# A change to a kernel

A Trainium2 kernel in Tile. Each change is traced through the code before it is run; then its result is given, and at the end why.

## The inputs

From the reference program:

~~~python
D_MODEL = 1024
BATCH = 1
SEQ = 1024
DEPTH = 1
HEAD_DIM = 64
N_HEADS = 4
BRANCH_W = N_HEADS * HEAD_DIM
N_BRANCH = 4
Q_BLOCK = 128
CMP_BLOCK = 32
SEL_BLOCK = 64
SEL_TOPK = 16
NSA_WINDOW = 512
SWA_WINDOW = 128
SWA_KV_HEADS = 2
RET_CHUNK = 128
RMS_EPS = 1e-6
LN_EPS = 1e-5
NEG_INF = -1e30
TINY = 1e-30
FORCED_SCORE = 1e4
IN_WIDTHS = (
    BRANCH_W, 6 * HEAD_DIM, 3 * N_HEADS, BRANCH_W,
    BRANCH_W, SWA_KV_HEADS * HEAD_DIM, SWA_KV_HEADS * HEAD_DIM, BRANCH_W,
    BRANCH_W, BRANCH_W, BRANCH_W, BRANCH_W,
    BRANCH_W, BRANCH_W, BRANCH_W, BRANCH_W,
)
IN_W = sum(IN_WIDTHS)
IN_OFFSETS = tuple(int(v) for v in np.cumsum(IN_WIDTHS)[:-1])
D_MIX = D_MODEL
D_CONF = D_MIX // 4
D_ATT = D_MIX // 4
D_SC = D_MIX // 4
D_POOL = D_MIX - D_CONF - D_ATT - D_SC
N_ATT_HEADS = D_ATT // HEAD_DIM
CONF_KERNEL = 31
SC_KERNEL = 3
POOL_WINDOWS = (2, 4, 8, 16)
N_POOL_GROUPS = len(POOL_WINDOWS)
POOL_GROUP_DIM = D_POOL // N_POOL_GROUPS
D_FF = 4 * D_MODEL
def setup_inputs(seed=0):
    out = dict(first_inputs(seed))
    for name, value in second_inputs(seed + 1).items():
        if name != "x":
            out[name + "_2"] = value
    return out
def setup_inputs(seed=0):
    import zlib
    import numpy as np
    out = dict(_drawn_inputs(seed))
    spreads = {}
    factors = {'b_ada': 3.53,
     'norm_g': 3.641,
     'cmp_pos': 8.0,
     'sink': 200.0,
     'b_forget_2': 8.0,
     'conf_ln_g_2': 3.643,
     'conf_ln_b_2': 21.35,
     'pool_scale_2': 2.775,
     'g_ple_pre_2': 5.764}
    for name, (base, spread) in spreads.items():
        noise = np.random.default_rng([zlib.crc32(name.encode()), seed]).standard_normal(out[name].shape)
        drawn = base * np.exp(spread * noise) if base else spread * noise
        out[name] = jnp.asarray(drawn.astype(out[name].dtype))
    for name, factor in factors.items():
        out[name] = (out[name] * factor).astype(out[name].dtype)
    return out
~~~

## The kernel

This version passes the check below. Parts that the changes do not touch are left out, as marked.

~~~python
from contextlib import ExitStack
import numpy as np
import concourse.bass as bass
import concourse.tile as tile
from concourse import mybir
from concourse._compat import with_exitstack
F32 = mybir.dt.float32
F32R = mybir.dt.float32r
AF = mybir.ActivationFunctionType
ALU = mybir.AluOpType
AX = mybir.AxisListType
PSUM = bass.MemoryType.PSUM
DRAM = bass.MemoryType.DRAM
P = 128
S = 1024
D = 1024
NT = S // P
KC = D // P
NEG = -1e30
# ... lines 20 to 26 stand in the diff
    f = np.float32
    p = np.arange(P)[:, None]
    c = {}
    rel = p + 896 - np.arange(1024)[None, :]
    c["trel"] = np.where(rel >= 0, -rel, NEG)
    rel = p + 512 - np.arange(640)[None, :]
    c["wrel"] = np.where((rel >= 0) & (rel < 512), -rel, NEG)
    rel = p + 128 - np.arange(256)[None, :]
    b = np.where((rel >= 0) & (rel < 128), -rel, NEG)
    c["brel"], c["brel2"] = b[:, :128], b[:, 128:]
    t = (np.arange(NT)[None, :, None] * P + p[:, :, None])
    dist = t - (np.arange(32)[None, None, :] * 32 + 31)
    c["crel"] = np.where(dist >= 0, -dist, NEG).reshape(P, 256)
    lg = np.log(f(1.0) - np.asarray(2.0 ** (-5.0 - np.arange(4)), f)).astype(f)
    i = np.arange(P)
    diff = (i[None, :] - i[:, None]).astype(f)
# ... lines 43 to 46 left out
    c["zeta"] = np.repeat(zeta.T, 64, axis=1)
    c["ident"] = np.eye(P)
# ... lines 49 to 59 left out
    for names in (_C1, _C2):
        a = np.concatenate([np.asarray(c[n], f) for n, _ in names], axis=1)
        assert a.shape == (P, sum(k for _, k in names))
        out.append(np.ascontiguousarray(a, f))
    return out
@with_exitstack
def hybrid_then_mix_kernel(ctx: ExitStack, tc, I, c1, c2, out, dbg=None, upto=99):
    nc = tc.nc
    ve, ac, po, pe, sy = nc.vector, nc.scalar, nc.gpsimd, nc.tensor, nc.sync
    dbg = dbg or {}
    main = ctx.enter_context(tc.tile_pool(name="main", bufs=1))
    ps = ctx.enter_context(tc.tile_pool(name="ps", bufs=1, space=PSUM))
    dram = ctx.enter_context(tc.tile_pool(name="dram", bufs=1, space=DRAM))
    NBLK, NW = _T["NBLK"], _T["NW"]
    uid = [0, 0]
    cur = [main]
    def nm(s):
        uid[0] += 1
        return f"{s}_{uid[0]}"
    def blk(dt=F32, shape=(P, 1024)):
        return main.tile(list(shape), dt, name=nm("blk"), tag="blk", bufs=NBLK)
    def tmp(tag, n, bufs=2, dt=F32):
        return cur[0].tile([P, n], dt, name=nm(tag), tag=tag, bufs=bufs)
    def small(n, tag="sm", bufs=12):
        return main.tile([P, n], F32, name=nm(tag), tag=f"{tag}{n}", bufs=bufs)
    def bank(tag, bufs):
        return ps.tile([P, 512], F32, name=nm(tag), tag=tag, bufs=bufs)
    def mmb():
        return bank("mm", _T["MM"])
    def stb():
        return bank("s", _T["SB"])
    def trb():
        return bank("t", _T["TB"])
    def obk():
        return bank("o", _T["OB"])
    stream_pos = {}
    class stream:
        def __init__(self, name, first):
            self.name = name
            stream_pos.setdefault(name, first)
        def __enter__(self):
            if self.name is None:
# ... lines 102 to 104 left out
        def __exit__(self, *a):
            if self.name is None:
# ... lines 107 to 110 left out
    def pick(key, pattern):
        i = turn.get(key, 0)
        turn[key] = i + 1
        return pattern[i % len(pattern)]
    def copy(dst, src, eng, scale=None):
        if eng == "a":
            return ac.activation(dst, src, AF.Copy, scale=1.0 if scale is None else scale)
        if scale is None:
            return ve.tensor_copy(dst, src)
        return ve.tensor_scalar_mul(dst, src, scale)
    def sub_lo(lo, x, hi, eng="v", scale=1.0):
        if eng == "p":
            po.tensor_tensor(lo, x, hi.bitcast(F32), op=ALU.subtract)
        else:
            ve.scalar_tensor_tensor(out=lo, in0=x, scalar=scale, in1=hi.bitcast(F32), op0=ALU.mult, op1=ALU.subtract)
# ... lines 126 to 136 left out
    def split_w(w, raws, per, n, tag, bufs, hieng, loeng):
        for b, raw in raws:
            hi = main.tile([P, per, n], F32R, name=nm("wh"), tag=tag, bufs=bufs or NW)
            lo = main.tile([P, per, n], F32R, name=nm("wl"), tag=tag, bufs=bufs or NW)
# ... lines 141 to 145 left out
    def load_w(srcs, n, kc=KC, per=None, tag="w", bufs=None, hieng=None, loeng=None, dma=None, order=None):
        per = per or min(kc, 1024 // n)
        w = W()
        w.h, w.l, w.per = {}, {}, per
        raws = []
        order = order or range(kc // per)
        for i, b in enumerate(order):
            raw = main.tile([P, per, n], F32, name=nm("wr"), tag=tag, bufs=bufs or NW)
            for src, c0 in srcs:
                (dma or sy).dma_start(raw[:, :, c0:c0 + src.shape[2]], src[:, b * per:(b + 1) * per, :])
            raws.append((b, raw))
            if len(raws) == _T["SG"] or i == len(order) - 1:
                split_w(w, raws, per, n, tag, bufs, hieng, loeng)
                raws = []
        w.hi = lambda k, c0, c1: w.h[k // per][:, k % per, c0:c1]
        w.lo = lambda k, c0, c1: w.l[k // per][:, k % per, c0:c1]
        return w
    def kview(ap):
        return ap.rearrange("(k p) n -> p k n", p=P)
    class A:
        def __init__(self, nk=KC):
            self.nk = nk
            self.h = [[None] * ((nk + 1) // 2) for _ in range(2)]
            self.l = [[None] * ((nk + 1) // 2) for _ in range(2)]
        def alloc(self, half, kp):
            if self.h[half][kp] is not None:
                return
            self.h[half][kp] = blk(F32R, (P, 2, 512))
            self.l[half][kp] = blk(F32R, (P, 2, 512))
        def hi(self, k, half, c0=0, c1=512):
            return self.h[half][k // 2][:, k % 2, c0:c1]
        def lo(self, k, half, c0=0, c1=512):
            return self.l[half][k // 2][:, k % 2, c0:c1]
    def mm3(dst, items):
        n = len(items)
        for i, (sh, sl, mh, ml) in enumerate(items):
            pe.matmul(dst, sh, mh, start=(i == 0), stop=False)
            pe.matmul(dst, sh, ml, start=False, stop=False)
            last = pe.matmul(dst, sl, mh, start=False, stop=(i == n - 1))
        return last
    pend = []
    def later(n, fn):
        pend.append([n, fn])
    convs = []
    def conv_steps(n):
        for _ in range(n):
# ... lines 192 to 196 left out
    def product_done(last):
        conv_steps(_T["CPP"])
        due = []
        for e in pend:
            e[0] -= 1
            if e[0] <= 0:
                due.append(e)
        for e in due:
            pend.remove(e)
            with tc.issue_after(last.ins):
                e[1]()
    def gemm_T(dst, w, c0, a, half, ks=None):
        return mm3(dst, [(w.hi(k, c0, c0 + P), w.lo(k, c0, c0 + P), a.hi(k, half), a.lo(k, half))
                         for k in (ks or range(a.nk))])
    def gemm_N(dst, a, t, w, c0, c1, ks=None):
        half, o = t // 4, (t % 4) * P
        return mm3(dst, [(a.hi(k, half, o, o + P), a.lo(k, half, o, o + P), w.hi(k, c0, c1), w.lo(k, c0, c1))
                  for k in (ks or range(a.nk))])
    def transpose(dst, src, ident):
        pe.transpose(dst, src, ident)
# ... lines 217 to 220 left out
    ident = C2["ident"]
# ... lines 222 to 227 left out
    for _, ap, o, n in vecs:
# ... lines 229 to 236 left out
    for name, _, _, n in vecs:
        V[name] = cols[:, o:o + n]
        o += n
    def rstd_of(dst, ss, n, eps, m=1):
# ... lines 241 to 243 left out
        ac.activation(scr, src, AF.Square, accum_out=dst)
# ... lines 245 to 249 left out
    cur[0] = start.enter_context(tc.tile_pool(name="st", bufs=1))
# ... lines 251 to 269 left out
    def proj(half, early=False):
        if half not in pin:
# ... lines 272 to 302 left out
    def x_norm(half):
        for t in range(4 * half, 4 * half + 4):
            xt = xin[t]
# ... lines 306 to 311 left out
        for kp in range(4):
# ... lines 313 to 327 left out
        dst = xT[half, kp][:, j, :]
        ac.activation(hT.hi(k, half), src, AF.Identity, scale=a_, bias=s_)
        ve.tensor_scalar(dst, src, a_, s_, op0=ALU.mult, op1=ALU.add)
        sub_lo(hT.lo(k, half), dst, hT.hi(k, half), "vp"[j])
    def x_mod(half, kps):
        for kp in kps:
# ... lines 334 to 336 left out
    def wcols(c0, n=256, **kw):
# ... lines 338 to 342 left out
    ve.scalar_tensor_tensor(out=sc[:], in0=sc[:], scalar=1.0, in1=V["c"], op0=ALU.add, op1=ALU.mult)
# ... lines 344 to 348 left out
    def ada(c0, n, new_u, new_w, dma, side=(), new_t=None):
# ... lines 350 to 370 left out
    def ada_cols(c0):
        us = ada(c0, 256, st_tile("adau", 6, [256]), st_tile("wada", _T["WB"], [4, 256]), load, _T["PEA"], st_tile("adat", 2, [256]))
# ... lines 373 to 390 left out
        elif c in "01" and int(c) < _T["PS"]:
# ... lines 392 to 401 left out
    for kp in range(4):
        if kp in _T["FW"]:
# ... lines 404 to 420 left out
        for q in range(4):
            w, c = first_w[q // 2], q % 2 * P
            for k in (2 * kp, 2 * kp + 1):
                wh, wl, ah, al = w.hi(k, c, c + P), w.lo(k, c, c + P), hT.hi(k, 0), hT.lo(k, 0)
# ... lines 425 to 460 left out
        for half in range(2):
            z_half(a, w, half, evac, ms)
    def z_half(a, w, half, evac, ms=(0, 1)):
        for m in ms:
            b = mmb()
            last = gemm_T(b[:], w, m * P, a, half)
# ... lines 467 to 476 left out
    class Y:
# ... lines 478 to 482 left out
        def hi(self, k, half, c0=0, c1=512):
            return self.h[k][:, half * 512 + c0:half * 512 + c1]
        def lo(self, k, half, c0=0, c1=512):
            return self.l[k][:, half * 512 + c0:half * 512 + c1]
# ... lines 487 to 505 left out
        for _ in range(n):
# ... lines 507 to 509 left out
    def pre(n=1):
        for b_, g in pre_todo[:n]:
            wm = kview(I["w_merge"][0, b_])
            w = load_w([(wm[:, :, g * 256:(g + 1) * 256], 0)], 256)
            for half in range(2):
                for m in range(2):
                    b = mmb()
                    last = gemm_T(b[:], w, m * P, hT, half)
# ... lines 518 to 520 left out
                    d = dram.tile([P, 512], F32, name=nm("pre"), tag=nm("pre"), bufs=1)
# ... lines 522 to 525 left out
    def branch_d():
        qT, kT = [blk(), blk()], [blk(), blk()]
        for half in range(2):
            if half:
# ... lines 530 to 532 left out
                cur[0] = att1.enter_context(tc.tile_pool(name="att1", bufs=1))
# ... lines 534 to 548 left out
        ac.activation(g2, g2, AF.Tanh, scale=0.5)
        ve.tensor_scalar(g2, g2, 0.5, 0.5, op0=ALU.mult, op1=ALU.add)
# ... lines 551 to 578 left out
                    (po if _T["QXP"] else ve).tensor_tensor(qx[:, p * P:(p + 1) * P], qT[p][:, cs], C1["xi"][:, p * P:(p + 1) * P], op=ALU.mult)
# ... lines 580 to 626 left out
    def q_stack(tiles, b, half, scales):
        cs = slice(half * 512, (half + 1) * 512)
        for hh in range(2):
            r, x_ = slice(hh * 64, hh * 64 + 64), slice(64 - hh * 64, 128 - hh * 64)
# ... lines 631 to 637 left out
    def k_stack(kh, kl, b, half):
        cs = slice(half * 512, (half + 1) * 512)
        for hh in range(2):
            r, x_ = slice(hh * 64, hh * 64 + 64), slice(64 - hh * 64, 128 - hh * 64)
# ... lines 642 to 644 left out
    def k_dup(kh, kl, b, half, r):
        cs = slice(half * 512, (half + 1) * 512)
        x_ = slice(64 - r.start, 128 - r.start)
# ... lines 648 to 650 left out
    def scores(qs, kh, kl, i, lo, diag=None):
        n = i - lo + 1
        for c0 in range(0, n, 4):
# ... lines 654 to 658 left out
            last = diag is not None and c0 + w // P == n
# ... lines 660 to 663 left out
    def pv(dst, Pm, n, lo, v, start=True, stop=True):
        for c0 in range(0, n, 4):
# ... lines 666 to 670 left out
            t3 = tp[:, :w * P].rearrange("p (j q) -> p j q", q=P)
# ... lines 672 to 684 left out
    def softmax_pair(i, lo, qs, kh, kl, bias, slopes, heads, sink=None, weight=None, diag=None, new=None, norm=None):
# ... lines 686 to 718 left out
    class Vals:
        def __init__(self, nh, spare=0):
            self.nh = nh
            self.per = 8 // nh
            shape = (P, self.per, nh, 2, 64)
            self.t = [cur[0].tile(list(shape), F32R, name=nm("cst"), tag="cst", bufs=2) if k < spare else blk(F32R, shape)
                      for k in range(NT // self.per)]
        def put(self, t, src, scale):
            d = self.t[t // self.per][:, t % self.per]
            s3 = src.rearrange("p (h c) -> p h c", c=64)
# ... lines 729 to 732 left out
    def to_tokens(vT):
        v = Vals(2)
        for c0 in range(0, NT, 4):
# ... lines 736 to 739 left out
            s3 = tp[:].rearrange("p (h c) -> p h c", c=64)
# ... lines 741 to 746 left out
        for half in range(2):
# ... lines 748 to 764 left out
    def branch_b():
# ... lines 766 to 780 left out
        def tile_of(p, i, qs):
            kh, kl = kd[p]
            o_ = obk()
            lo = max(0, i - 1)
# ... lines 785 to 790 left out
        return attend(y, lambda p: q_pair(908, p), tile_of, _T["FB"])
    def branch_a():
# ... lines 793 to 797 left out
        tp = trb()
# ... lines 799 to 820 left out
        for j, src in enumerate((kc2, vc2)):
# ... lines 822 to 827 left out
        ve.scalar_tensor_tensor(out=h2, in0=t[:64, :64], scalar=1.0, in1=hid[0:64, :64], op0=ALU.add, op1=ALU.mult)
# ... lines 829 to 857 left out
        def tile_of(p, i, qs):
# ... lines 859 to 891 left out
            lo = max(0, i - 4)
# ... lines 893 to 901 left out
        return attend(y, lambda p: q_pair(0, p), tile_of, _T["FA"])
    def branch_c():
# ... lines 904 to 920 left out
        def tile_of(p, i, ops):
# ... lines 922 to 924 left out
            for hh in range(2):
                f = cur[0].tile([P, 1024], F32, name=nm("Pm"), tag="Pm", bufs=_T["PM"])
                be = cur[0].tile([P, 1024], F32, name=nm("Pm"), tag="Pm", bufs=_T["PM"])
                for b, o, wd in scores(qs[hh], kh[hh], kl[hh], i, 0):
                    ac.activation(f[:, o:o + wd], b[:, :wd], AF.Sigmoid, scale=-1.0)
                    ac.activation(be[:, o:o + wd], b[:, :wd], AF.Sigmoid)
                for tl, fv in ((f, 1.0), (be, 0.0)):
                    po.affine_select(out=tl[:, n - P:n], in_=tl[:, n - P:n], pattern=[[-1, P]], compare_op=ALU.is_gt,
                                     fill=fv, base=0, channel_multiplier=1)
                ve.tensor_tensor_scan(out=f[:, n - 1::-1], data0=f[:, n - 1::-1], data1=f[:, n - 1::-1], initial=1.0,
                                      op0=ALU.mult, op1=ALU.min)
                (ve if hh else po).tensor_tensor(be[:, :n - 1], be[:, :n - 1], f[:, 1:n], op=ALU.mult)
                pv(o_[:, hh * 256:(hh + 1) * 256], be, i + 1, 0, v[0].at(2 * p + hh))
            y.put(p, i, o_)
        return attend(y, setup, tile_of, _T["FC"])
    acc_d = [[[dram.tile([P, 512], F32, name=f"acc{b}_{m}_{q}", tag=f"acc{b}_{m}_{q}", bufs=1) for q in range(2)]
              for m in range(KC)] for b in range(3)]
    gT = A()
    def merge(bi, y, step):
        wm = kview(I["w_merge"][0, bi])
        wb = kview(I["w_br"][0, bi])
        wbr = [None]
        def group(g):
            w = None
            if (bi, 2 * g, 0) not in pre_d:
                w = load_w([(wm[:, :, g * 256:(g + 1) * 256], 0)], 256)
            if g % 2 == 0:
                wbr[0] = load_w([(wb[:, :, g * 256:(g + 2) * 256], 0)], 512, kc=2, tag="w")
            for half in range(2):
                for m in range(2):
                    k = 2 * g + m
                    acc = tmp("acc", 512)
                    if step:
                        sy.dma_start(acc[:], acc_d[step - 1][k][half][:])
                    t = tmp("tz", 512)
                    if w is None:
                        sy.dma_start(t[:], pre_d[bi, k, half][:])
                    else:
                        gp = mmb()
                        gemm_T(gp[:], w, m * P, hT, half)
                        with stream(_T["STE"], -10000000):
                            ac.activation(t[:], gp[:], AF.Tanh, scale=0.5)
                    bp = mmb()
                    gemm_T(bp[:], wbr[0], (g % 2) * 256 + m * P, y, half)
                    with stream(_T["STE"], -10000000):
                        if step == 0:
                            ve.scalar_tensor_tensor(out=acc[:], in0=t[:], scalar=1.0, in1=bp[:], op0=ALU.add, op1=ALU.mult)
                        else:
                            ve.scalar_tensor_tensor(out=t[:], in0=t[:], scalar=1.0, in1=bp[:], op0=ALU.add, op1=ALU.mult)
                            po.tensor_tensor(acc[:], t[:], acc[:], op=ALU.add)
                        if step == 3:
                            if m == 0:
                                gT.alloc(half, g)
                            copy(gT.hi(k, half), acc[:], "a", 0.5)
                            sub_lo(gT.lo(k, half), acc[:], gT.hi(k, half), "v", 0.5)
                        else:
                            sy.dma_start(acc_d[step][k][half][:], acc[:])
        for g in range(4):
            fillers.append(lambda g=g: group(g))
    gate = main.tile([P, 8, 12], F32, name="agate", tag="agate", bufs=1)
    yd = branch_d()
    if _T["AG"] == 2:
        ada_gate()
    if "b" not in str(_T["FD"]):
        ada_gate_sum()
    for pq in range(2):
        for hf in range(2):
            dump(f"yd_{pq}_{hf}", yd.hi(pq, hf).bitcast(F32))
# ... lines 993 to 997 left out
    for pq in range(2):
        for hf in range(2):
            dump(f"ya_{pq}_{hf}", ya.hi(pq, hf).bitcast(F32))
    if upto <= 3:
        return
    merge(0, ya, 1)
    yc = branch_c()
    fill(4)
    for pq in range(2):
        for hf in range(2):
            dump(f"yc_{pq}_{hf}", yc.hi(pq, hf).bitcast(F32))
    merge(2, yc, 2)
    yb = branch_b()
    fill(4)
    merge(1, yb, 3)
    fill(4)
    for k in range(8):
        for hf in range(2):
            dump(f"mg_{k}_{hf}", gT.hi(k, hf).bitcast(F32))
# ... lines 1017 to 1022 stand in the diff
        half, o = t // 4, (t % 4) * P
        if t % 4 == 0:
            for kp in range(4):
                dst.alloc(half, kp)
        for g in range(2):
            tp = trb()
            for q in range(4):
                transpose(tp[:, q * P:(q + 1) * P], xn[:, (4 * g + q) * P:(4 * g + q + 1) * P], ident)
            for kp in (2 * g, 2 * g + 1):
                src = tp[:, (kp - 2 * g) * 256:(kp - 2 * g) * 256 + 256].rearrange("p (k t) -> p k t", k=2)
                copy(dst.h[half][kp][:, :, o:o + P], src, "a")
                sub_lo(dst.l[half][kp][:, :, o:o + P], src, dst.h[half][kp][:, :, o:o + P], "v")
    def ot(n=1024, bufs=3, tag="ot"):
        return cur[0].tile([P, n], F32, name=nm(tag), tag=f"{tag}{n}", bufs=bufs)
    def pre_norm(src, gb, scr):
        ss = small(1)
        sumsq(ss[:], src, scr)
        r = small(1)
        rstd_of(r[:], ss[:], D, 1e-6)
        ve.scalar_tensor_tensor(out=scr, in0=src, scalar=r[:, 0:1], in1=gb, op0=ALU.mult, op1=ALU.mult)
        return scr
    def half_w(w_ap, n, in_blk, order=None):
        return load_w([(w_ap[:, :, n * 512:(n + 1) * 512], 0)], 512, order=order, **(dict(tag="blk", bufs=NBLK) if in_blk else {}))
    def out_phase(a, w, evac0, finish, ks=None, early=()):
        for t in range(NT):
            for n in range(t in early, 2):
                m = mmb()
                last = gemm_N(m[:], a, t, w[n], 0, 512, ks)
                evac0(t, n, m)
# ... lines 1052 to 1058 stand in the diff
    row = {}
    def bcast(ap):
        t = ot(1024, 3, "gb")
        ac.dma_start(t[:], ap)
        return t
    gb = bcast(gate_d[:])
    fg = bcast(I["final_g"].rearrange("(o n) -> o n", o=1).to_broadcast([P, 1024]))
    gp = bcast(I["g_mix_pre_2"].to_broadcast([P, 1024]))
    def evac_out1(t, n, m):
        cs = slice(n * 512, (n + 1) * 512)
        if n == 0:
            xt[t] = ot(1024, 2, "xt")
            sy.dma_start(xt[t][:], x[t * P:(t + 1) * P, :])
            row[t] = ot(1024, 2, "row")
        r = row[t][:, cs]
        ve.tensor_mul(r, m[:], gb[:, cs])
        po.tensor_tensor(r, xt[t][:, cs], r, op=ALU.add)
        sumsq(ssq[t][:, n:n + 1], r, xt[t][:, cs])
    def finish_out1(t):
# ... lines 1078 to 1081 left out
        X = row[t]
        ve.scalar_tensor_tensor(out=X[:], in0=X[:], scalar=r[:, 0:1], in1=fg[:], op0=ALU.mult, op1=ALU.mult)
        sy.dma_start(x2_d[t][:], X[:])
        if "x2" in dbg:
            sy.dma_start(dbg["x2"][t * P:(t + 1) * P, :], X[:])
        xn = pre_norm(X[:], gp[:], ot(1024, 2, "xn")[:])
        later(3, lambda: to_T(hT2, t, xn))
    w_o = kview(I["w_out"][0])
    out_phase(gT, [half_w(w_o, 0, False), half_w(w_o, 1, True)], evac_out1, finish_out1)
    w_in2 = kview(I["w_in_2"][0])
    mix = A()
    def wcols2(*c):
        n = 256 // len(c)
        return load_w([(w_in2[:, :, a:a + n], i * n) for i, a in enumerate(c)], 256)
    def conf_group(m):
        u, w = blk(), wcols2(m * P, 256 + m * P)
        def evac(b, j, half):
            cs = slice(half * 512, (half + 1) * 512)
            if j == 0:
                copy(u[:, cs], b[:], "v")
            else:
                t = tmp("tz", 512)
                ac.activation(t[:], b[:], AF.Tanh, scale=0.5)
                ve.scalar_tensor_tensor(out=u[:, cs], in0=t[:], scalar=1.0, in1=u[:, cs], op0=ALU.add, op1=ALU.mult)
# ... lines 1106 to 1116 left out
    ac.dma_start(dw_r[:], I["w_conf_dw_2"][0])
    sc_r = blk(F32, (3, 256))
    ac.dma_start(sc_r[:], I["w_sc_2"][0])
    dwc = main.tile([P, 2, 34], F32, name="dwc", tag="dwc", bufs=1)
    for m in range(2):
        tp = trb()
        transpose(tp[:, :31], dw_r[:, m * P:(m + 1) * P], ident[:31, :31])
        transpose(tp[:, 31:34], sc_r[:, m * P:(m + 1) * P], ident[:3, :3])
        ve.tensor_scalar_mul(dwc[:, m, 0:31], tp[:, 0:31], 0.5)
        ve.tensor_copy(dwc[:, m, 31:34], tp[:, 31:34])
    def tap(acc, u, l, w, first, c0=0, c1=S):
        if first:
            ve.tensor_scalar_mul(acc[:, c0:c1], u[:, c0:c1], w)
        else:
            c = max(c0, l)
            ve.scalar_tensor_tensor(out=acc[:, c:c1], in0=u[:, c - l:c1 - l], scalar=w, in1=acc[:, c:c1], op0=ALU.mult, op1=ALU.add)
    us, accs = [], [blk(), blk()]
    def conv(m, half):
        for l in range(31):
            tap(accs[m], us[m], l, dwc[:, m, 30 - l:31 - l], l == 0, half * 512, half * 512 + 512)
            yield
    first, conf_evac = [], []
    for m in range(2):
        u, w, evac = conf_group(m)
        us.append(u)
        first.append(w)
        conf_evac.append(evac)
        z_half(hT2, w, 0, evac)
        convs.append(conv(m, 0))
# ... lines 1146 to 1150 left out
    ph = ctx.enter_context(ExitStack())
    cur[0] = ph.enter_context(tc.tile_pool(name="att2", bufs=1))
    def xb(dt=F32, shape=(P, 1024)):
        return cur[0].tile(list(shape), dt, name=nm("xb"), tag="xb", bufs=2)
# ... lines 1155 to 1168 left out
    ve.scalar_tensor_tensor(out=fe[:], in0=f2, scalar=-1.0, in1=f2, op0=ALU.mult, op1=ALU.min)
    ac.activation(fe[:], fe[:], AF.Exp)
    ac.activation(fe[:], fe[:], AF.Ln, bias=1.0)
    ve.scalar_tensor_tensor(out=f2, in0=f2, scalar=0.0, in1=fe[:], op0=ALU.min, op1=ALU.subtract)
    cF, lf, on = [cur[0].tile([4, 1024], F32, name=nm("Pm"), tag="Pm", bufs=_T["PM"]) for _ in range(3)]
    po.memset(on[:], 1.0)
    for g in range(2):
        tp = trb()
# ... lines 1177 to 1179 left out
    ve.tensor_tensor_scan(out=cF[:], data0=on[:], data1=lf[:], initial=0.0, op0=ALU.mult, op1=ALU.add)
# ... lines 1181 to 1204 left out
    def conf_rest():
        wp = W()
        raw = main.tile([P, 2, 256], F32, name=nm("wr"), tag="w", bufs=NW)
        hi, lo = [cur[0].tile([P, 2, 256], F32R, name=nm("wp"), tag="wp", bufs=2) for _ in range(2)]
# ... lines 1209 to 1211 left out
        wp.hi = lambda k, c0, c1: hi[:, k, c0:c1]
        wp.lo = lambda k, c0, c1: lo[:, k, c0:c1]
        sa = A(2)
        for half in range(2):
# ... lines 1216 to 1253 left out
        for half in halves:
# ... lines 1255 to 1258 left out
    def short_conv(m):
        if True:
# ... lines 1261 to 1268 left out
            z_group(hT2, load_w([(w_in2[:, :, 1540 + m * P:1540 + (m + 1) * P], 0)], 128),
# ... lines 1270 to 1274 left out
    def pooling():
        bd = cur[0].tile([P, 2, P], F32, name="bd", tag="bd", bufs=1)
        po.memset(bd[:], 0.0)
        for g in range(4):
            r = slice((g % 2) * 64, (g % 2) * 64 + 64)
            ac.dma_start(bd[r, g // 2, r], I["w_pool_2"][0, g])
        gs = [blk(), blk()]
        z_group(hT2, wcols2(2052), lambda b, m, half: copy(gs[m][:, half * 512:(half + 1) * 512], b[:], "a"))
        for m in range(2):
            g = gs[m]
            s0, s1 = g, blk()
            steps = (1, 2) if m == 0 else (1, 2, 4, 8)
            def shift_add(eng, dst, src, l, r=slice(0, P)):
                eng.tensor_tensor(dst[r, l:], src[r, :S - l], src[r, l:], op=ALU.add)
                copy(dst[r, :l], src[r, :l], "v")
            s2 = blk()
            shift_add(po, s1, g, 1)
            if m == 0:
                lo_, hi_ = slice(0, 64), slice(64, 128)
                shift_add(po, s2, s1, 2, hi_)
                ve.tensor_copy(s2[lo_, :], s1[lo_, :])
                fin, fre = s2, s1
            else:
                lo_, hi_ = slice(0, 64), slice(64, 128)
                shift_add(po, s2, s1, 2)
                shift_add(po, s1, s2, 4)
                shift_add(po, s2, s1, 8, hi_)
                ve.tensor_copy(s2[lo_, :], s1[lo_, :])
                fin, fre = s2, s1
            ve.scalar_tensor_tensor(out=fre[:, 16:], in0=fin[:, 16:], scalar=C2["invw"][:, m:m + 1], in1=g[:, 16:],
                                    op0=ALU.mult, op1=ALU.subtract)
            ve.tensor_mul(fre[:, :16], fin[:, :16], C2["icnt"][:, m * 16:(m + 1) * 16])
            ve.tensor_sub(fre[:, :16], fre[:, :16], g[:, :16])
            for half in range(2):
                cs = slice(half * 512, (half + 1) * 512)
                b = mmb()
                pe.matmul(b[:], bd[:, m, :], fre[:, cs], start=True, stop=True)
                ac.activation(fin[:, cs], b[:], AF.Copy, scale=V["pool_scale"][:, m:m + 1])
            y32[6 + m] = fin
    def second_qk():
        qk1, w, evac = qk_group(1)
        z_group(hT2, w, evac)
        qk.append(qk1)
    gains = []
    def load_gains():
        for name in ("g_mix_post_2", "g_mlp_pre_2"):
            gains.append(row_bcast(I[name].to_broadcast([P, 1024]), 1024))
    def out_early():
        for t in range(NT // 2):
            m = mmb()
            gemm_N(m[:], mix, t, w_half[0], 0, 512, ks_o)
# ... lines 1326 to 1329 left out
            ve.tensor_mul(early[t], m[:], gains[0][:, :512])
            yield
    steps = dict(A=attention(0), B=attention(1), c=conf_rest(), e=out_early())
    works = dict(g=load_gains, s0=lambda: short_conv(0), s1=lambda: short_conv(1), t=lambda: conv_steps(140), q=second_qk, p=pooling)
# ... lines 1334 to 1339 left out
    w_o = kview(I["w_out_2"][0])
    w_half, ks_o = [None, None], [2 * b + j for b in _T["KS"] for j in range(2)]
    ssq_all = main.tile([P, 2 * NT], F32, name="ssr", tag="ssr", bufs=1)
    ssq2 = [ssq_all[:, 2 * t:2 * t + 2] for t in range(NT)]
    early = {}
    def out_weights():
        w_half[0] = half_w(w_o, 0, False, _T["KS"])
    works["w"] = out_weights
    for n in _T["WORK"].split():
        for _ in range(int(n[1:]) if n[0] in "ABce" and n[1:] else 1):
            works[n[0] if n[0] in steps else n]()
        conv_steps(_T["CS"] if n[0] in "A" else 0)
    for k in range(8):
        for hf in range(2):
            dump(f"{('conf', 'att', 'sc', 'pool')[k // 2]}_{k % 2}_{hf}", mix.hi(k, hf).bitcast(F32))
    ph.close()
    uid[1] = 0
# ... lines 1357 to 1362 stand in the diff
    gpost, gpre = gains
    def evac_out2(t, n, m):
        cs = slice(n * 512, (n + 1) * 512)
        if n == 0 or t in early:
            row[t] = ot(1024, 2, "row")
            xt[t] = ot(1024, 2, "xt")
            sy.dma_start(xt[t][:], x2_d[t][:])
        scr = ot(512, 2, "scr")
        sumsq(ssq[t][:, n:n + 1], m[:], scr[:])
        ve.tensor_mul(row[t][:, cs], m[:], gpost[:, cs])
    def finish_out2(t):
        s_ = small(1)
        ve.tensor_add(s_[:], ssq[t][:, 0:1], ssq[t][:, 1:2])
        r = small(1)
        rstd_of(r[:], s_[:], D, 1e-6)
        X = xt[t]
        for c0, c1, src in [(0, 512, early[t]), (512, 1024, row[t][:, 512:])] if t in early else [(0, 1024, row[t][:])]:
            ve.scalar_tensor_tensor(out=X[:, c0:c1], in0=src, scalar=r[:, 0:1], in1=X[:, c0:c1], op0=ALU.mult, op1=ALU.add)
        sy.dma_start(h2_d[t][:], X[:])
# ... lines 1382 to 1470 stand in the diff
        if j == 0:
            row[t] = blk()
            xt[t] = blk()
            sy.dma_start(xt[t][:], proj_d[t][:])
        r = row[t][:, cs]
        e = xt[t][:, cs]
        ac.activation(r, m, AF.Tanh, scale=0.5)
        ve.scalar_tensor_tensor(out=r, in0=r, scalar=1.0, in1=e, op0=ALU.add, op1=ALU.mult)
        sumsq(ssq[t][:, j:j + 1], r, e)
        (po if _T["PLP"][j] == "p" else ve).tensor_tensor(r, r, lpost[:, cs], op=ALU.mult)
    def finish_ple(t):
        n = len(pieces(t))
        s_ = small(1)
        ve.tensor_tensor(s_[:], ssq[t][:, 0:1], ssq[t][:, 1:2], op=ALU.add)
        if n == 3:
            ve.tensor_tensor(s_[:], s_[:], ssq[t][:, 2:3], op=ALU.add)
        r = small(1)
        rstd_of(r[:], s_[:], D, 1e-6)
        for c0 in (0, 512):
            cs = slice(c0, c0 + 512)
# ... lines 1491 to 1498 stand in the diff
            evac_ple(t, j, c0, c1, m[:, :c1 - c0])
            product_done(last)
        finish_ple(t)
    ph.close()
_INS = ["x", "c", "w_ada", "b_ada", "norm_g", "w_in", "cmp_pos", "cmp_w1", "cmp_w2", "sink", "w_merge", "w_br", "w_out",
        "final_g", "p_2", "g_mix_pre_2", "w_in_2", "b_forget_2", "w_conf_dw_2", "conf_ln_g_2", "conf_ln_b_2",
        "w_conf_pw_2", "w_sc_2", "w_pool_2", "pool_scale_2", "w_out_2", "g_mix_post_2", "g_mlp_pre_2", "w_up_2",
        "w_down_2", "g_mlp_post_2", "g_ple_pre_2", "w_ple_gate_2", "w_ple_proj_2", "g_ple_post_2"]
def kernel(**inputs):
    import concourse.bacc as _bacc
    from concourse.bass_utils import run_bass_kernel_spmd as _run
    nc = _bacc.Bacc("TRN2", target_bir_lowering=False, num_devices=1)
    arrays, aps = {}, {}
    data = {name: np.ascontiguousarray(inputs[name]) for name in _INS}
    data["const_1"], data["const_2"] = _shape_constants()
    for name, a in data.items():
        arrays[f"in_{name}_dram"] = a
        aps[name] = nc.dram_tensor(f"in_{name}_dram", a.shape, mybir.dt.from_np(a.dtype), kind="ExternalInput").ap()
# ... lines 1517 to 1521 left out
~~~

## The check

Each version is built for the chip and then run in the instruction-level simulator with its race detector on. The run must end, and the outputs must be finite and agree with the reference within bounds. A version can fail by a data race, a semaphore race, a deadlock, NaN or inf, wrong values, a read of memory that it has not written, or a refusal by the build. The simulator fills memory that was never written with NaN and refuses most reads of bytes that still belong to an earlier tile. Tile gives a tile its slot at its first write; tiles of one tag take their slots in the order in which the code first writes them, while other ready work may be reordered; a deadlock over slots is found when the kernel is built.

## Change 1, to the kernel above

~~~diff
--- before.py
+++ after.py
@@ -20,7 +20,7 @@
 LOW = -3e38
 SLOPES = [2.0 ** -2, 2.0 ** -4, 2.0 ** -6, 2.0 ** -8]
 QS = 0.125
-_T = dict(STA='s', XN1=0, PWT=1, PO='0x1', PO2={}, PS=2, PSX=0, PSE='a', PB=99, PEA=(0, 1, 4), WB=8, XL=3, CLO='p', STE=None, STW=None, ST1='b', ST2='b', PLP='pvv', WLO2='p', QXP=1, LW='vp', LM=4, FD={0: 'g', 1: 'b', 6: 'g'}, FW=(0, 2), AG=0, PREO=(0, 2, 1), PMB=0, PWB=1, PM=3, SG=2, FA={(0, 2): 'g', (0, 3): 'mmm', (0, 7): 'qm', (1, 0): 'gg', (1, 6): 'gz'}, FB={(0, 3): 'm', (0, 7): 'qm', (1, 3): 'm', (1, 5): 'z', (1, 7): 'm'}, FC={(0, 3): 'mm', (0, 7): 'q', (1, 3): 'zm', (1, 6): 'm'}, NORM='v', NORM2='v', CS=8, MM=2, SB=2, TB=3, OB=1, WHI='aaav', WLO='pv', PTH='a', NW=9, NBLK=31, PTB=2, XN=1, AS=(2, 4, 6, 7), CPP=2, CALT=1, WORK='s0 A A A A A A A A s1 q t B c B B c c B p w B 5 6b c c c 4 0a 1a g 6a 7 3a 2 e e c c c B e B c B 1b e 0b 3b', KS=(2, 0, 3, 1))
+_T = dict(STA='s', XN1=0, PWT=1, PO='0x1', PO2={}, PS=2, PSX=0, PSE='a', PB=99, PEA=(0, 1, 4), WB=8, XL=3, CLO='p', STE=None, STW=None, ST1='b', ST2='b', PLP='pvv', WLO2='p', QXP=1, LW='vp', LEAD=4, FD={0: 'g', 1: 'b', 6: 'g'}, FW=(0, 2), AG=0, PREO=(0, 2, 1), PMB=0, PWB=1, PM=3, SG=2, FA={(0, 2): 'g', (0, 3): 'mmm', (0, 7): 'qm', (1, 0): 'gg', (1, 6): 'gz'}, FB={(0, 3): 'm', (0, 7): 'qm', (1, 3): 'm', (1, 5): 'z', (1, 7): 'm'}, FC={(0, 3): 'mm', (0, 7): 'q', (1, 3): 'zm', (1, 6): 'm'}, NORM='v', NORM2='v', CS=8, MM=2, SB=2, TB=3, OB=1, WHI='aaav', WLO='pv', PTH='a', NW=9, NBLK=31, PTB=2, XN=1, AS=(2, 4, 6, 7), CPP=2, CALT=1, WORK='s0 A A A A A A A A s1 q t B c B B c c B p w B 5 6b c c c 4 0a 1a g 6a 7 3a 2 e e c c c B e B c B 1b e 0b 3b', KS=(2, 0, 3, 1))
 _C1 = [("trel", 1024), ("wrel", 640), ("crel", 256), ("brel", 128), ("brel2", 128), ("dm", 512), ("xi", 256), ("zeta", 256)]
 _C2 = [("ident", 128), ("causal", 128), ("nsl", 4), ("isl", 4), ("valid", 1), ("gch", 2), ("invw", 2), ("icnt", 32), ("neg1", 2)]
 def _shape_constants():
@@ -1017,6 +1017,7 @@
     if upto <= 4:
         return
     att1.close()
+    xn_d = [dram.tile([P, 1024], F32, name=f"xn_{t}", tag=f"xn_{t}", bufs=1) for t in range(NT)]
     x2_d = [dram.tile([P, 1024], F32, name=f"x2_{t}", tag=f"x2_{t}", bufs=1) for t in range(NT)]
     h2_d = [dram.tile([P, 1024], F32, name=f"h2_{t}", tag=f"h2_{t}", bufs=1) for t in range(NT)]
     def to_T(dst, t, xn):
@@ -1052,7 +1053,7 @@
                 product_done(last)
             finish(t)
     hT2 = A()
-    xt = {}
+    xt, xns = {}, {}
     ph = ctx.enter_context(ExitStack())
     cur[0] = ph.enter_context(tc.tile_pool(name="out1", bufs=1))
     ssq = [cur[0].tile([P, 2], F32, name=f"ssq{t}", tag=f"ssq{t}", bufs=1) for t in range(NT)]
@@ -1357,6 +1358,8 @@
     if upto <= 6:
         return
     hn = A()
+    mlp = ctx.enter_context(ExitStack())
+    keep = mlp.enter_context(tc.tile_pool(name="keep", bufs=1))
     ph = ctx.enter_context(ExitStack())
     cur[0] = ph.enter_context(tc.tile_pool(name="out2", bufs=1))
     ssq = ssq2
@@ -1382,89 +1385,282 @@
         if "h2" in dbg:
             sy.dma_start(dbg["h2"][t * P:(t + 1) * P, :], X[:])
         xn = pre_norm(X[:], gpre[:], ot(1024, 2, "xn")[:])
-        later(3, lambda: to_T(hn, t, xn))
+        xns[t] = xn
+        if t < NT - 2:
+            sy.dma_start(xn_d[t][:], xn)
+        if t < 4:
+            later(3, lambda: to_T(hn, t, xn))
     out_phase(mix, [w_half[0] or half_w(w_o, 0, False, _T["KS"]), half_w(w_o, 1, True, _T["KS"])], evac_out2, finish_out2,
               ks_o, early)
     w_up, w_down = kview(I["w_up_2"][0]), kview(I["w_down_2"][0])
-    def up_start(f):
-        return A(4), [load_w([(w_up[:, :, f * 512 + g * 256:f * 512 + (g + 1) * 256], 0)], 256) for g in range(2)]
-    def up_part(up, w, half, g):
-        up.alloc(half, g)
-        for m in range(2):
-            b = mmb()
-            last = gemm_T(b[:], w[g], m * P, hn, half)
-            r = blk(F32, (P, 512))
-            ac.activation(r[:], b[:], AF.Relu)
-            ac.activation(r[:], r[:], AF.Square)
-            k = 2 * g + m
-            copy(up.hi(k, half), r[:], "v")
-            sub_lo(up.lo(k, half), r[:], up.hi(k, half), "v")
-            product_done(last)
-    up, w = up_start(0)
-    for g in range(2):
-        up_part(up, w, 0, g)
+    NG = 16
+    mlp_o = {i: [dram.tile([P, 2, 512], F32, name=f"s{i}_{q}", tag=f"s{i}_{q}", bufs=1) for q in range(NG // 2)]
+             for i in ("a11", "a12", "a22", "s1", "s2", "s3", "s4")}
+    def chunks(hi, lo):
+        return lambda k: (hi[k // 2][:, k % 2, :], lo[k // 2][:, k % 2, :])
+    def product(dst, w, x, first):
+        for k in range(4):
+            (wh, wl), (xh, xl) = w(k), x(k)
+            pe.matmul(dst, wh, xh, start=first and k == 0, stop=False, skip_group_check=True)
+            pe.matmul(dst, wh, xl, start=False, stop=False, skip_group_check=True)
+            last = pe.matmul(dst, wl, xh, start=False, stop=k == 3, skip_group_check=True)
+        return last
+    def t_pair(t):
+        o = t * P
+        if t + 4 < NT - 2:
+            xb = ot(1024, 2, "xn")
+            ac.dma_start(xb[:], xn_d[t + 4][:])
+        else:
+            xb = xns[t + 4]
+        xa = ot(1024, 2, "xt")
+        ac.dma_start(xa[:], xn_d[t][:])
+        d, e = ot(1024, 2, "row"), ot(1024, 2, "row")
+        k1, k2 = slice(0, 512), slice(512, 1024)
+        ve.tensor_tensor(d[:, k1], xb[:, k1], xa[:, k1], op=ALU.subtract)
+        ve.tensor_tensor(e[:, k1], xb[:, k2], d[:, k1], op=ALU.subtract)
+        ve.tensor_tensor(d[:, k2], xb[:, k2], xb[:, k1], op=ALU.subtract)
+        ve.tensor_tensor(e[:, k2], xa[:, k2], e[:, k1], op=ALU.subtract)
+        for name, src in (("t1", d[:, k1]), ("b22", xb[:, k2]), ("t2", e[:, k1]), ("t3", d[:, k2]), ("t4", e[:, k2])):
+            if name not in parts:
+                parts[name] = [[blk(F32R, (P, 2, 512)) for _ in range(2)] for _ in range(2)]
+            hi, lo = parts[name]
+            tp = trb()
+            for q in range(4):
+                transpose(tp[:, q * P:(q + 1) * P], src[:, q * P:(q + 1) * P], ident)
+            for kp in range(2):
+                s3 = tp[:, kp * 256:kp * 256 + 256].rearrange("p (k t) -> p k t", k=2)
+                copy(hi[kp][:, :, o:o + P], s3, "a")
+                sub_lo(lo[kp][:, :, o:o + P], s3, hi[kp][:, :, o:o + P], "v")
+    parts = {}
+    def right(name):
+        if name in ("b11", "b21"):
+            k0 = 4 * (name == "b21")
+            return lambda k: (hn.hi(k0 + k, 0), hn.lo(k0 + k, 0))
+        return chunks(*parts[name])
+    def up_p1(pa, a, wa):
+        last = product(a[:], lambda k: wa(k), right("b11"), True)
+        copy(pa[:, 0], a[:], "a")
+        product_done(last)
+    def relu2(x):
+        ac.activation(x, x, AF.Square)
+    def up_p2(pa, a, wa):
+        last = product(a[:], lambda k: wa(4 + k), right("b21"), False)
+        ac.activation(pa[:, 1], a[:], AF.Relu)
+        relu2(pa[:, 1])
+        product_done(last)
+    def up_tile():
+        return keep.tile([P, 2, 512], F32, name=nm("pa"), tag="pa", bufs=4)
+    lead = []
+    for g in range(_T["LEAD"]):
+        w = load_w([(w_up[:, :, g * P:(g + 1) * P], 0)], P)
+        pa, a = up_tile(), mmb()
+        wa = lambda k, w=w: (w.hi(k, 0, P), w.lo(k, 0, P))
+        up_p1(pa, a, wa)
+        if g == 0:
+            for t in range(3):
+                t_pair(t)
+        up_p2(pa, a, wa)
+        if g == 1:
+            t_pair(3)
+        lead.append(pa)
     assert not pend
     ph.close()
     if upto <= 7:
         return
     ph = ctx.enter_context(ExitStack())
+    cur[0] = ph.enter_context(tc.tile_pool(name="up", bufs=1))
+    def wslot(shape):
+        return main.tile([P] + list(shape), F32R, name=nm("wh"), tag="w", bufs=NW)
+    def up_group(g):
+        raw = cur[0].tile([P, 8, 256], F32R, name=nm("wu"), tag="wu", bufs=2)
+        rf = raw[:].bitcast(F32)
+        for fh in range(2):
+            c0 = fh * 2048 + g * P
+            sy.dma_start(rf[:, :, fh * P:(fh + 1) * P], w_up[:, :, c0:c0 + P])
+        a11, a12, a21, a22 = rf[:, :4, :P], rf[:, 4:, :P], rf[:, :4, P:], rf[:, 4:, P:]
+        s23, s14 = wslot((2, 4, P)), wslot((2, 4, P))
+        f23, f14 = s23[:].bitcast(F32), s14[:].bitcast(F32)
+        ve.tensor_tensor(f14[:, 0], a21, a22, op=ALU.add)
+        ve.tensor_tensor(f23[:, 0], f14[:, 0], a11, op=ALU.subtract)
+        ve.tensor_tensor(f23[:, 1], a11, a21, op=ALU.subtract)
+        ve.tensor_tensor(f14[:, 1], a12, f23[:, 0], op=ALU.subtract)
+        if g >= len(lead):
+            ha = wslot((8, P))
+            copy(ha[:], rf[:, :, :P], "a")
+            sub_lo(raw[:, :, :P], rf[:, :, :P], ha[:])
+            wa = lambda k: (ha[:, k], raw[:, k, :P])
+            pa, a = up_tile(), mmb()
+            up_p1(pa, a, wa)
+        else:
+            pa = lead[g]
+        h23 = wslot((2, 4, P))
+        copy(h23[:], f23, "a")
+        sub_lo(s23[:], f23, h23[:])
+        b, c = stb(), trb()
+        ub = blk(F32, (P, 2, 512))
+        last = product(b[:], lambda k: (h23[:, 0, k], s23[:, 0, k]), right("t2"), True)
+        ve.tensor_tensor(ub[:, 0], b[:], pa[:, 0], op=ALU.add)
+        product_done(last)
+        if g >= len(lead):
+            up_p2(pa, a, wa)
+        last = product(b[:], lambda k: (h23[:, 1, k], s23[:, 1, k]), right("t3"), False)
+        ve.tensor_tensor(ub[:, 1], b[:], pa[:, 0], op=ALU.add)
+        product_done(last)
+        h14 = wslot((2, 4, P))
+        copy(h14[:], f14, "a")
+        sub_lo(s14[:], f14, h14[:])
+        last = product(c[:], lambda k: (h14[:, 0, k], s14[:, 0, k]), right("t1"), True)
+        ve.tensor_tensor(ub[:, 1], c[:], ub[:, 1], op=ALU.add)
+        product_done(last)
+        h22 = wslot((4, P))
+        copy(h22[:], a22, "a")
+        sub_lo(raw[:, 4:, P:], a22, h22[:])
+        last = product(b[:], lambda k: (h22[:, k], raw[:, 4 + k, P:]), right("t4"), False)
+        ve.tensor_tensor(pa[:, 0], b[:], pa[:, 0], op=ALU.add)
+        product_done(last)
+        last = product(c[:], lambda k: (h14[:, 1, k], s14[:, 1, k]), right("b22"), False)
+        ve.tensor_tensor(ub[:, 0], c[:], ub[:, 0], op=ALU.add)
+        product_done(last)
+        for x_ in (ub[:, 1], pa[:, 0], ub[:, 0]):
+            ac.activation(x_, x_, AF.Relu)
+            relu2(x_)
+        us = [cur[0].tile([P, 512], F32, name=nm("us"), tag="us", bufs=6) for _ in range(3)]
+        po.tensor_tensor(us[0][:], ub[:, 0], ub[:, 1], op=ALU.add)
+        po.tensor_tensor(us[1][:], us[0][:], pa[:, 1], op=ALU.subtract)
+        po.tensor_tensor(us[2][:], pa[:, 0], us[1][:], op=ALU.subtract)
+        po.tensor_tensor(ub[:, 0], pa[:, 1], ub[:, 0], op=ALU.subtract)
+        for name, src in (("a11", pa[:, 1]), ("a22", ub[:, 1]), ("s1", us[0][:]), ("s2", us[1][:]), ("a12", pa[:, 0]),
+                          ("s4", us[2][:]), ("s3", ub[:, 0])):
+            sy.dma_start(mlp_o[name][g // 2][:, g % 2, :], src)
+    for g in range(NG):
+        up_group(g)
+    ph.close()
+    mlp.close()
+    ph = ctx.enter_context(ExitStack())
     cur[0] = ph.enter_context(tc.tile_pool(name="mlp", bufs=1))
     def ple_weights(n):
         return half_w(kview(I["w_ple_gate_2"][0]), n, n == 0)
     def bcast2(ap):
-        t = ot(1024, 2, "gb")
+        t = blk()
         ac.dma_start(t[:], ap)
         return t
-    acc = [None] * NT
+    acc = [ot(1024, 8, "acc") for _ in range(NT)]
     hg = A()
-    mpost = bcast2(I["g_mlp_post_2"].to_broadcast([P, 1024]))
-    ppre = bcast2(I["g_ple_pre_2"].to_broadcast([P, 1024]))
-    FB = 8
-    def finish_mlp(t):
+    gains = {}
+    def finish_mlp(t, after):
+        if not gains:
+            gains["post"] = bcast2(I["g_mlp_post_2"].to_broadcast([P, 1024]))
+            gains["pre"] = bcast2(I["g_ple_pre_2"].to_broadcast([P, 1024]))
         X = blk()
         sy.dma_start(X[:], h2_d[t][:])
         ss = small(1)
         sumsq(ss[:], acc[t][:], ot(1024, 1, "scr")[:])
         w = blk()
-        po.tensor_tensor(w[:], acc[t][:], mpost[:], op=ALU.mult)
+        po.tensor_tensor(w[:], acc[t][:], gains["post"][:], op=ALU.mult)
         r = small(1)
         rstd_of(r[:], ss[:], D, 1e-6)
         ve.scalar_tensor_tensor(out=acc[t][:], in0=w[:], scalar=r[:, 0:1], in1=X[:], op0=ALU.mult, op1=ALU.add)
         if "h3" in dbg:
             sy.dma_start(dbg["h3"][t * P:(t + 1) * P, :], acc[t][:])
-        xn = pre_norm(acc[t][:], ppre[:], X[:])
-        later(_T["LM"], lambda: to_T(hg, t, xn))
-    for f in range(FB):
-        if f:
-            up, w = up_start(f)
-            for g in range(2):
-                for half in range(2):
-                    up_part(up, w, half, g)
+        xn = pre_norm(acc[t][:], gains["pre"][:], X[:])
+        later(after, lambda: to_T(hg, t, xn))
+    n1, n2 = slice(0, 512), slice(512, 1024)
+    order = (("a11", "b11"), ("s2", "t2"), ("s3", "t3"), ("a22", "t4"), ("s1", "t1"), ("s4", "b22"), ("a12", "b21"))
+    def add(dst, a, b, op=ALU.add):
+        ve.tensor_tensor(dst, a, b, op=op)
+    def evac_down(stage, i, b, j):
+        lo_, hi_ = acc[j], acc[j + 4]
+        c11, c12, c21, c22 = lo_[:, n1], lo_[:, n2], hi_[:, n1], hi_[:, n2]
+        if stage == 0:
+            if i == 0:
+                copy(c11, b, "a")
+            elif i == 1:
+                add(c12, b, c11)
+            elif i == 2:
+                add(c22, b, c12)
+            elif i == 3:
+                add(c21, b, c22)
+            elif i == 4:
+                add(c22, b, c22)
+                add(c12, b, c12)
+            elif i == 5:
+                add(c12, b, c12)
+            else:
+                add(c11, b, c11)
+            return
+        if i == 0:
+            run[j] = cur[0].tile([P, 512], F32, name=nm("run"), tag="run", bufs=4)
+            copy(run[j][:], b, "a")
+            add(c11, b, c11)
+        elif i == 1:
+            add(run[j][:], b, run[j][:])
+            add(c12, run[j][:], c12)
+        elif i == 2:
+            add(run[j][:], b, run[j][:])
+            add(c22, run[j][:], c22)
+            add(c21, run[j][:], c21)
+        elif i == 3:
+            add(c21, b, c21)
+        elif i == 4:
+            add(c22, b, c22)
+            add(c12, b, c12)
+        elif i == 5:
+            add(c12, b, c12)
         else:
-            for g in range(2):
-                up_part(up, w, 1, g)
-        if f == FB - 1:
-            w_ple = ple_weights(0)
-        ws = [None, None]
-        order = [(n, t) for n in range(2) for t in range(NT)] if f < FB - 1 else [(n, t) for t in range(NT) for n in range(2)]
-        for n, t in order:
-            if ws[n] is None:
-                ws[n] = load_w([(w_down[:, 4 * f:4 * f + 4, n * 512:(n + 1) * 512], 0)], 512, kc=4)
-            b = mmb()
-            last = gemm_N(b[:], up, t, ws[n], 0, 512)
-            cs = slice(n * 512, (n + 1) * 512)
-            if f == 0:
-                if acc[t] is None:
-                    acc[t] = ot(1024, 8, "acc")
-                copy(acc[t][:, cs], b[:], "v")
-            else:
-                ve.tensor_add(acc[t][:, cs], acc[t][:, cs], b[:])
+            add(c11, b, c11)
+    run = {}
+    w_ple = [None, None]
+    for stage in range(2):
+        raws, ts = {}, {}
+        for fh, nh in ((0, 0), (0, 1), (1, 1), (1, 0)):
+            for q in range(4):
+                r = blk(F32, (P, 2, 512))
+                k0 = fh * 16 + stage * 8 + 2 * q
+                sy.dma_start(r[:], w_down[:, k0:k0 + 2, nh * 512:(nh + 1) * 512])
+                raws[fh, nh, q] = r
+        for i, (sn, tn) in enumerate(order):
+            if stage == 1 and i == 5:
+                w_ple[0] = ple_weights(0)
+            banks = [mmb(), mmb(), stb(), stb()] if i % 2 == 0 else [trb(), trb(), trb(), obk()]
+            for q in range(4):
+                b11, b12, b22, b21 = (raws[k + (q,)] for k in ((0, 0), (0, 1), (1, 1), (1, 0)))
+                if i == 1:
+                    t1, t2 = blk(F32, (P, 2, 512)), blk(F32, (P, 2, 512))
+                    add(t1[:], b12[:], b11[:], ALU.subtract)
+                    add(t2[:], b22[:], t1[:], ALU.subtract)
+                    add(b12[:], b22[:], b12[:], ALU.subtract)
+                    ts["t1", q], ts["t2", q], ts["t3", q] = t1, t2, b12
+                elif i == 3:
+                    add(ts["t2", q][:], b21[:], ts["t2", q][:], ALU.subtract)
+                    ts["t4", q] = ts["t2", q]
+                T = {"b11": b11, "b22": b22, "b21": b21}.get(tn) or ts[tn, q]
+                S_ = blk(F32R, (P, 2, 512))
+                sf = S_[:].bitcast(F32)
+                sy.dma_start(sf, mlp_o[sn][stage * 4 + q][:])
+                sh, th, tl = wslot((2, 512)), wslot((2, 512)), wslot((2, 512))
+                copy(sh[:], sf, "a")
+                copy(th[:], T[:], "a")
+                sub_lo(S_[:], sf, sh[:])
+                sub_lo(tl[:], T[:], th[:])
+                for c in range(2):
+                    first, stop = q == 0 and c == 0, q == 3 and c == 1
+                    for j in range(4):
+                        ts_ = slice(j * P, (j + 1) * P)
+                        d = banks[j][:]
+                        pe.matmul(d, sh[:, c, ts_], th[:, c, :], start=first, stop=False)
+                        pe.matmul(d, sh[:, c, ts_], tl[:, c, :], start=False, stop=False)
+                        last = pe.matmul(d, S_[:, c, ts_], th[:, c, :], start=False, stop=stop)
+            for j in range(4):
+                evac_down(stage, i, banks[j][:], j)
             product_done(last)
-            if f == FB - 1 and n == 1:
-                finish_mlp(t)
+            if stage == 1 and i == 4:
+                for t in range(4, 8):
+                    finish_mlp(t, 1)
+    for t in range(4):
+        finish_mlp(t, 2 + t)
     lpost = bcast2(I["g_ple_post_2"].to_broadcast([P, 1024]))
     ssq = [cur[0].tile([P, 3], F32, name=f"sst{t}", tag=f"sst{t}", bufs=1) for t in range(NT)]
-    last_t = NT - 1
+    last_t = 3
     pieces = lambda t: [(0, 512), (512, 768), (768, 1024)] if t == last_t else [(0, 512), (512, 1024)]
     def evac_ple(t, j, c0, c1, m):
         cs = slice(c0, c1)
@@ -1491,8 +1687,8 @@
             rw = row[t][:, cs]
             ve.scalar_tensor_tensor(out=rw, in0=rw, scalar=r[:, 0:1], in1=acc[t][:, cs], op0=ALU.mult, op1=ALU.add)
             sy.dma_start(out[t * P:(t + 1) * P, cs], rw)
-    w_ple = [w_ple, ple_weights(1)]
-    for t in range(NT):
+    w_ple[1] = ple_weights(1)
+    for t in (4, 5, 6, 7, 0, 1, 2, 3):
         for j, (c0, c1) in enumerate(pieces(t)):
             m = mmb()
             last = gemm_N(m[:, :c1 - c0], hg, t, w_ple[c0 // 512], c0 % 512, c0 % 512 + c1 - c0)
~~~

### Trace

1. Hunks in order.
- `_T`: `LM=4` goes, `LEAD=4` comes.
- `xn_d`: eight DRAM tiles, one per token tile.
- `xns = {}` beside `xt`.
- New pool `keep`, opened before `out2`.
- `finish_out2`: keeps `xns[t] = xn`, stores it for `t < NT - 2`, and transposes only `t < 4`.
- `t_pair`, `right`, `up_p1`, `up_p2` and the lead loop: tags `xn1024`, `xt1024`, `row1024` (2 slots each), `blk`, `t`, `mm`, `pa`, `w`.
- `up_group`: pool `up`, tags `wu`, `us`, `w`, `blk`, `pa`, banks `a`, `b`, `c`.
- Down phase: `mlp_o`, `acc`, `run`, all eight PSUM banks.
- PLE: `last_t = 3` and the token order 4, 5, 6, 7, 0, 1, 2, 3.

2. Is `LM` still read? Its only printed use was `later(_T["LM"], ...)`, which the diff removes. `LEAD` is read by `for g in range(_T["LEAD"])`. No missing key shows.

3. Algebra of the up product. With xa = token tile t and xb = t+4, `d[:, k1]` is b12-b11 (T1), `e[:, k1]` is b22-T1 (T2), `d[:, k2]` is b22-b12 (T3), and `e[:, k2]` is b21-T2 (minus the usual T4). In `up_group`, f14[0]=a21+a22, f23[0]=that-a11, f23[1]=a11-a21, f14[1]=a12-f23[0]. Bank b takes P6, then P6+P7, then P6+P7+P4'. Bank c takes P5, then P5+P3. Results:
- ub[0] = P1+P6, then adds P5+P3, which is C12.
- ub[1] = P1+P6+P7, then adds P5, which is C22.
- pa[0] = P1+P6+P7+P4', which is C21.
- pa[1] = P1+P2, which is C11.

All four blocks are right.

4. PSUM accumulation after a read: bank a is copied after P1 and then P2 is added with `first` False. The Trainium skill's PSUM page says a matmul without `first_mm` adds where the bit is set, that engine reads and writes leave the bits alone, and that a synchronised read in mid-group is allowed. The tile keeps its bank between the two products, so nothing else clears those bits. Values hold.

5. Do the transposed tiles exist for `right("b11")`? It reads `hn.hi(k0 + k, 0)`, half 0 only, and `to_T(hn, t, xn)` runs for t = 0..3, which fills half 0. The t = 3 entry falls due three products after being queued; out_phase still has products for t = 4..7. `assert not pend` follows the lead loop. Covered.

6. Slots of tag `xn1024` in pool `out2`. In `finish_out2`, `xn = pre_norm(X[:], gpre[:], ot(1024, 2, "xn")[:])` makes one tile for each t = 0..7, with bufs=2. Readers:
- t = 0..3: the store to `xn_d[t]` and `to_T`.
- t = 4, 5: the store only, since 4, 5 < 6.
- t = 6, 7: no store and no `to_T`. Their only later readers are in `t_pair`, through `xb = xns[t + 4]`, taken when t+4 >= 6, that is t = 2 and t = 3.

So once out_phase is over, tiles 6 and 7 sit in the two slots until t_pair(2) and t_pair(3) have read them.

7. Order of the t_pair calls. The lead loop at g = 0 runs `for t in range(3): t_pair(t)`, so 0, 1, 2; at g = 1 it runs `t_pair(3)`. In t_pair(0), t+4 = 4 < 6, so `xb = ot(1024, 2, "xn")` asks for another tile of the same tag, first written by `ac.dma_start(xb[:], xn_d[t + 4][:])`. Is a slot free for it?

The tag is `f"{tag}{n}"` = "xn1024" and `cur[0]` is still `out2`, because `ph.close()` comes only after the lead loop. This is the ninth tile of a two-slot tag. Tile 5 can be released after its store, and tile 7 takes that slot; tile 6 took tile 4's. The ninth tile therefore needs tile 6 or tile 7 released. A release depends on all traced accessors, so it needs t_pair(2) or t_pair(3).

8. Can t_pair(2) be scheduled ahead of t_pair(0)? Its reads of xns[6] are `ve.tensor_tensor(d[:, k1], xb[:, k1], xa[:, k1], ...)`, the `e[:, k1]` line and the `d[:, k2]` line, plus the transposes of `xb[:, k2]` for b22. The d and e tiles are `ot(1024, 2, "row")`. Tiles of one tag are first written in code order, so t_pair(2)'s d gets its slot only after the d and e of t_pair(0) and of t_pair(1).

The d of t_pair(0) is first written from its xb, which is the load that has no slot. t_pair(2) thus waits on t_pair(0)'s xb, and that xb waits on t_pair(2) or t_pair(3). The `xt1024` tag adds a second link: the third xa needs the first xa released, and that tile is read by t_pair(0)'s subtraction.

t_pair(3) is no way out, being behind the same tags. The cycle closes on any schedule.

9. Does anything shorten the lives of tiles 6 and 7? `xns[t] = xn` holds the very AP; no copy is made and no DRAM version of 6 or 7 exists. The middle trip t = 1 also asks for a new xn tile (5 < 6). Only t = 2 and t = 3 use the kept tiles. The call order thus puts both requests for new slots in front of both reads that free slots.

10. Remaining places. In the down phase, k0 = fh*16 + stage*8 + 2q runs over chunks 0..31, matching `mlp_o[sn][stage * 4 + q]` with groups g = 2q, 2q+1 (plus 8 per stage). `evac_down` gives c11 = P1+P2, c12 = P1+P6+P5+P3, c22 = P1+P6+P7+P5 and c21 = P1+P6+P7+P4', with `run` carrying stage 1's partial sums. At i = 4 of stage 1, c21 and c22 are complete, so finishing tokens 4..7 there reads whole rows. GpSimd's additions `po.tensor_tensor(us[0][:], ...)` take SBUF operands only, which satisfies the rule that GpSimd cannot touch PSUM. The totals of SBUF space cannot be formed, since tiles of `main` lie in left-out lines.

11. Weighing. The arithmetic, the PSUM accumulation and the DRAM indices hold up. The cycle on `xn1024` is certain: two live tiles in two slots, a third demanded first, and the freeing reads queued behind it through `row1024`. It is expected to be found while the kernel is built, before any instruction runs. It would be reported as a slot deadlock rather than a refusal for space or operands, though an unseen space overflow could come earlier.

Verdict before the run: it deadlocks (chance of passing: 4 in 100).

### Result

The version deadlocked.

~~~text
DeadlockException: Deadlock detected!
Tile xn_2869_14818 (needed by I-14819, InstDMACopy from kernel.py::1412) is waiting for a slot of tag 'xn1024' of pool 'out2' (bufs=2); all of that tag's slots are held by xn_2850_14661, xn_2861_14734.
Tile xt_2907_14948 (needed by I-14949, InstDMACopy from kernel.py::1416) is waiting for a slot of tag 'xt1024' of pool 'out2' (bufs=2); all of that tag's slots are held by xt_2870_14820, xt_2899_14895.
If the tiles on a line above must be live at the same time, raise bufs= for their tag or give some of them another tag.
  line 1714, in kernel: with tile.TileContext(nc, schedule_with_timeline_sim=True) as tc:
~~~

## Why change 1 failed

Another version passed the same check. Against the failing version (the hunks that bear on the fault; 4 others are left out):

~~~diff
--- before.py
+++ after.py
@@ -1408,7 +1408,7 @@
     def t_pair(t):
         o = t * P
         if t + 4 < NT - 2:
-            xb = ot(1024, 2, "xn")
+            xb = main.tile([P, 1024], F32, name=nm("wr"), tag="w", bufs=NW)
             ac.dma_start(xb[:], xn_d[t + 4][:])
         else:
             xb = xns[t + 4]
~~~

The message's `xn_2869_14818` is the `xb` of `t_pair(0)`. It comes from `xb = ot(1024, 2, "xn")` and is first written by `ac.dma_start(xb[:], xn_d[t + 4][:])`.

Both slots of `xn1024` are held. By the code the holders are the last two results of `finish_out2`, t = 6 and t = 7, kept by `xns[t] = xn`. `if t < NT - 2` gives these two no DRAM copy, so they live until `xb = xns[t + 4]` is read in `t_pair(2)` and `t_pair(3)`.

Counting `nm` calls, `xt_2870` and `xt_2899` are the `xa` tiles of `t_pair(0)` and `t_pair(1)`, and `xt_2907` is that of `t_pair(2)`. The third `xa` needs the first or second released. Both are read by subtractions that need the `xb` of their own call, which has no slot. The reads that would free tiles 6 and 7 thus sit behind the load waiting for them.

The deciding rule is Tile's: tiles of one tag share `bufs` slots and are first written in code order. The code calls `t_pair` in the order 0, 1, 2, 3.

The repair loads `xb` into tag `w` of `main`, where `NW=9` and no slot waits on `t_pair(2)`. This cures the cycle; it does not silence the check.

On a chip. The build stops while the instructions are being ordered, so no program exists and nothing reaches a chip.

The trace in hindsight. The forecast was right, and by the true cause. Steps 6 to 8 decided it: two kept tiles in two slots, a ninth `xn1024` tile wanted first, and the freeing reads queued behind it. Recounted: the `xb` of `t_pair(0)` is the ninth tile of a two-slot tag and that of `t_pair(1)` the tenth, 4 and 5 below `NT - 2` = 6, k0 up to 30 with chunk 31. 

Step 8 put `row1024` first and `xt1024` as "a second link". The message names `xt1024`; the `row1024` wait also follows from the code but is not reported.

The result settles the doubt in step 11 that a space overflow might come earlier. Step 10 formed no space sum, because the lines it needs are left out. The algebra of steps 3 and 10 and the accumulation of step 4 were not run in this version.

To carry over. When a change keeps tiles of a rotating tag alive for later calls, count them against `bufs` and check whether an earlier call requests a new tile of that tag before the calls that free the kept ones. Follow the other tags those later calls need, since their order can close the cycle.
